# A change to a kernel

A Trainium2 kernel in raw Bass. Each change is traced through the code before it is run; then its result is given, and at the end why.

## The inputs

From the reference program:

~~~python
D_MODEL = 2048
BATCH = 1
SEQ = 256
DEPTH = 1
GRID_W = 64
D_MIX = D_MODEL
NH_A = 4
DH_A = D_MIX // 2 // NH_A
W_A = NH_A * DH_A
NH_B = 8
DH_B = (D_MIX - W_A) // NH_B
W_B = NH_B * DH_B
CHUNK = 64
WIN_ROWS_MAX = 8
WIN_COLS = 16
D_FF = ((8 * D_MODEL // 3 + 255) // 256) * 256
CONV_W = 3
N_MOD = 6
N_GATES = 4 * NH_A
IN_SIZES = (W_A, W_A, W_A, W_A, N_GATES, W_B, W_B, W_B)
IN_COLS = sum(IN_SIZES)
IN_SPLITS = tuple(int(s) for s in np.cumsum(IN_SIZES)[:-1])
EPS = 1e-6
HEAD_DIM = 64
A_Q_HEADS = 16
A_KV_HEADS = 4
A_GROUP = A_Q_HEADS // A_KV_HEADS
WINDOW = 128
B_HEADS = 16
BLOCK = 128
D_FF_2 = ((8 * D_MODEL // 3 + 255) // 256) * 256
A_Q_W = A_Q_HEADS * HEAD_DIM
A_KV_W = A_KV_HEADS * HEAD_DIM
B_W = B_HEADS * HEAD_DIM
IN_SPLITS_2 = (A_Q_W, A_KV_W, A_KV_W, B_W, B_W, B_W, D_MODEL, D_MODEL)
IN_WIDTH = sum(IN_SPLITS_2)
IN_OFFSETS = tuple(int(o) for o in np.cumsum(IN_SPLITS_2)[:-1])
_drawn_inputs = setup_inputs
def setup_inputs(seed=0):
    out = dict(first_inputs(seed))
    for name, value in second_inputs(seed + 1).items():
        if name != "x":
            out[name + "_2"] = value
    return out
def setup_inputs(seed=0):
    import zlib
    import numpy as np
    out = dict(_drawn_inputs(seed))
    spreads = {}
    factors = {'g_norm1': 7.778,
     'g_head_a': 8.0,
     'rpb': 8.0,
     'g_norm2': 7.418,
     'conv_b': 8.0,
     'norm_mix_g_2': 5.243,
     'sink_logits_2': 20.412,
     'norm_ffn_g_2': 4.088,
     'norm_final_g_2': 7.626}
    for name, (base, spread) in spreads.items():
        noise = np.random.default_rng([zlib.crc32(name.encode()), seed]).standard_normal(out[name].shape)
        drawn = base * np.exp(spread * noise) if base else spread * noise
        out[name] = __import__('jax').numpy.asarray(drawn.astype(out[name].dtype))
    for name, factor in factors.items():
        out[name] = (out[name] * factor).astype(out[name].dtype)
    return out
~~~

## The kernel

This version passes the check below. Parts that the changes do not touch are left out, as marked.

~~~python
from contextlib import ExitStack
import concourse.bass as bass
from concourse import mybir
F32 = mybir.dt.float32
F32R = mybir.dt.float32r
I32 = mybir.dt.int32
ALU = mybir.AluOpType
ACT = mybir.ActivationFunctionType
AX_X = mybir.AxisListType.X
P = 128
S = 256
ST = S // P
CW = 512
KB = 2
# ... lines 15 to 19 left out
class Gemm:
# ... lines 21 to 40 left out
    def bank(self, e):
        return (self.chunk0 + e) % 2
    def col(self, i, e):
        return self.col0 + e * self.col_e + i * self.col_i
# ... lines 45 to 68 left out
def two_blocks(nc, x, c, w_ada, b_ada, g_norm1, w_in, b_gates, g_head_a, rpb, w_out, g_norm2, w_up,
# ... lines 70 to 72 left out
    DT = D // P
    F = w_down.shape[1]
    FT = F // P
    HA = b_gates.shape[1] // 4
    DA = g_head_a.shape[1] // HA
    WA = HA * DA
# ... lines 79 to 83 left out
    DB = WA // HB
    HS, HK, DH = 16, 4, 64
    NJ = GR + 2
    w_ada, w_in, w_out, w_up, w_down = w_ada[0], w_in[0], w_out[0], w_up[0], w_down[0]
# ... lines 88 to 94 stand in the diff
        g = Gemm(w, chunks, last.block0 + last.chunks * last.nb if last else 0,
                 last.chunk0 + last.chunks if last else 0, col0, col_e, col_i, rot, k0, kts)
        gemms.append(g)
        return g
    HK1 = DT // 2
    g_in_a0 = gemm(w_in, 3 * WA // CW, kts=HK1)
    g_in_a1 = gemm(w_in, 3 * WA // CW, k0=HK1, kts=HK1)
    g_in_b = gemm(w_in, 3 * WA // CW, col0=GATES0 + 4 * HA)
    g_in_o = gemm(w_in, WA // CW, col0=3 * WA, rot=WA // P // KB)
    g_out = gemm(w_out, D // CW, rot=WA // P // KB)
# ... lines 105 to 114 left out
    ctx = ExitStack()
    def sb(name, shape, dt=F32, scope=ctx):
        return scope.enter_context(nc.sbuf_tensor(name, shape, dt))
    def sem(name):
        return ctx.enter_context(nc.semaphore(name))
    with ctx:
# ... lines 121 to 125 left out
        hcol = sb("hcol", [P, 3, 8])
        bg = sb("bg", [HA, 4])
        raw = sb("raw", [P, RING, KB, CW])
        w_hi = sb("w_hi", [P, RING, KB, CW], F32R)
        w_lo = sb("w_lo", [P, RING, KB, CW], F32R)
# ... lines 131 to 136 stand in the diff
        diag = sb("diag", [P, ST, P])
        vcol = sb("vcol", [P, 3, 104])
        junk = sb("junk", [P, CW])
        mod = sb("mod", [P, 4, DT])
# ... lines 141 to 152 stand in the diff
        ada_ring = sb("ada_ring", [P, AR, ADA_W], scope=s1)
        sel = sb("sel", [HA, HA, P], scope=s1)
        pick = sb("pick", [P, 4 * DT - 1], scope=s1)
        srow = sb("srow", [2 * DT, P], scope=s1)
        mask_f = sb("mask_f", [P, S], scope=s1)
# ... lines 158 to 175 stand in the diff
        na_sc = proj[:, 0, 2 * WA:3 * WA].rearrange("p (b t s) -> p b t s", b=2, t=2)
        na_pt = proj[:, 1, WA:2 * WA].rearrange("p (b t s) -> p b t s", b=2, t=2)
        na_bias = gate2[:, 0:4 * NJ * GW].rearrange(
            "p (b j c) -> p b j c", b=4, j=NJ)
        xt1 = proj[:, :, QB0 + WA:QB0 + 2 * WA].rearrange("p t (b n) -> p b t n", b=2)
        def by_row(a):
            return a.rearrange("p (r c) -> p r c", c=GW)
        def na_out(kp):
            return proj[:, :, QB0 + 2 * kp * DB:QB0 + 2 * (kp + 1) * DB].rearrange("p t (a s) -> p a t s", a=2)
        s1.close()
# ... lines 186 to 191 stand in the diff
        s2.close()
        s3 = ExitStack()
        proj2 = sb("proj2", [P, ST, N_QKV2], scope=s3)
        gates2 = sb("gates2", [P, ST, 2 * D], scope=s3)
        tmp = sb("tmp", [P, 7488], scope=s3)
        sink = sb("sink", [P, HS], scope=s3)
        s3.close()
        s4 = ExitStack()
        m_hi = sb("m_hi", [P, DT, S], F32R, scope=s4)
        m_lo = sb("m_lo", [P, DT, S], F32R, scope=s4)
        s4.close()
        gp = [ctx.enter_context(nc.psum_tensor(f"gp{i}", [P, ST, CW], F32)) for i in range(2)]
        tp = ctx.enter_context(nc.psum_tensor("tp", [P, 4, CW], F32))
# ... lines 205 to 211 left out
        ada_summed = sem("ada_summed")
# ... lines 213 to 216 left out
        in_sum = sem("in_sum")
# ... lines 218 to 243 left out
        xt_ready = sem("xt_ready")
# ... lines 245 to 247 left out
        act_chain = sem("act_chain")
        dve_chain = sem("dve_chain")
        pool_chain = sem("pool_chain")
# ... lines 251 to 256 stand in the diff
        ml_t = sem("ml_t")
        ml_tq = sem("ml_tq")
        ml_s = sem("ml_s")
# ... lines 260 to 263 left out
        ml_den = sem("ml_den")
# ... lines 265 to 406 left out
        def _(sp):
            def load(g, i, e, j):
# ... lines 409 to 412 left out
                sp.dma_start(raw[:, s], g.w[:, g.kt(j):g.kt(j) + KB, bass.ds(g.col(i, e), CW)]
# ... lines 414 to 417 left out
            def load_ada(n, which):
# ... lines 419 to 424 left out
                sp.dma_start(ada1[1 - which][:, n % 4, :],
# ... lines 426 to 433 left out
            prime(g_in_a0)
# ... lines 435 to 438 left out
            for j in range(g_in_a0.nb):
                load(g_in_a0, 0, 1, j)
            for b in range(-1, g_in_a0.chunks * g_in_a0.nb):
                if b >= 4:
                    c_, j = (b + 4) // g_in_a0.nb, b % g_in_a0.nb
                    g, c_ = (g_in_a0, c_) if c_ < g_in_a0.chunks else (g_in_a1, c_ - g_in_a0.chunks)
# ... lines 445 to 466 left out
        def _(pool):
# ... lines 468 to 475 left out
            link(nc.gpsimd.memset(pick[:, 2 * DT - 1:2 * DT], 1.0))
            nc.gpsimd.memset(ones[:, :], 1.0).then_inc(const_ready, 1)
            with nc.allow_non_contiguous_dma(reason="gate columns"):
# ... lines 479 to 484 stand in the diff
            pred(mask_f[:, 0:P], ALU.is_ge, NEG, 0, [[1, P]], -1)
            link(nc.gpsimd.memset(mask_b[:, :], 0.0))
# ... lines 487 to 489 left out
            def ada(a, k, col):
# ... lines 491 to 497 left out
                pool.dma_start(ada_ring[:, s, :], w_ada[k * P:(k + 1) * P, col:col + ADA_W]
# ... lines 499 to 516 left out
            def add_x(g, buf, c_):
                for t in range(ST):
                    pool.wait_ge(drained[t], g.chunk0 + c_ + 1)
                    xs = xres[:, t, c_ * CW:(c_ + 1) * CW]
                    nc.gpsimd.tensor_tensor(xs, xs, buf[:, c_ % 2, t, :], ALU.add).then_inc(x_final, 1)
# ... lines 522 to 530 left out
            for c_ in range(g_in_a1.chunks):
                n1 = min(4 * c_ + 7, IN_A_ADA + AR)
                ada_cols(range(n0, n1))
# ... lines 534 to 541 stand in the diff
                ada_gate(n)
            for n in range(HB):
                window(n)
# ... lines 545 to 561 left out
            pool.dma_start(gate2[:, :], bass.AP(tensor=g_final.tensor, offset=g_final.offset,
                                                ap=[[0, P], [1, D]])).then_inc(gain_landed, 16)
            pool.dma_start(sink[:, :], bass.AP(tensor=sink_logits_2.tensor, offset=sink_logits_2.offset,
# ... lines 565 to 588 left out
            def step_b(i, e, first):
                for t in range(ST):
                    pool.wait_ge(drained[t], g_brb.chunk(i, e) + 1)
                    m = gates2[:, t, bass.ds(g_brb.col(i, e), CW)]
                    nc.gpsimd.tensor_tensor(m, m, gates2[:, t, bass.ds(D + g_brb.col(i, e), CW)],
                                            ALU.add).then_inc(merged, 1)
# ... lines 595 to 598 left out
            pool.dma_start(gate2[:, :], bass.AP(tensor=norm_final_g_2.tensor, offset=norm_final_g_2.offset,
                                                ap=[[0, P], [1, D]])).then_inc(gain_landed, 16)
        @block.scalar
        def _(act):
            link = chain(act_chain, act)
            def split(g, i, e, j):
# ... lines 605 to 608 left out
                nc.scalar.copy(w_hi[:, s], raw[:, s]).then_inc(hi_ready, 1)
# ... lines 610 to 637 left out
            def drain_proj(g, dst, col0):
                def drain(i, e):
                    chunk_done(g, i, e)
                    nc.scalar.copy(dst[:, 0, bass.ds(col0 + i * 2 * CW + e * CW, CW)], gp[g.bank(e)][:, 0, :]
                                   ).then_inc(drained[0], 1)
                return drain
# ... lines 644 to 660 left out
            def high_affine(kps):
                for kp in kps:
# ... lines 663 to 673 left out
                    nc.scalar.copy(h_hi[:, 2 * kp:2 * kp + 2, :], hf[:, kp % 2]).then_inc(h_high, 1)
            def high(g, full0, src):
                for kp in range(NP8):
# ... lines 677 to 679 left out
                    nc.scalar.copy(h_hi[:, 2 * kp:2 * kp + 2, :], src[:, kp % 2]).then_inc(h_high, 1)
            def high_direct(base, kps, dst, scale=None):
                for kp in kps:
                    act.wait_ge(xt_ready, base + kp + 1)
                    src = tp[:, kp % 4, :].rearrange("p (a s) -> p a s", a=2)
                    if scale is None:
                        last = nc.scalar.copy(dst[:, 2 * kp:2 * kp + 2, :], src)
# ... lines 687 to 712 left out
            nc.scalar.copy(vcol[:, 0, :], tp[:, 0, 0:104]).then_inc(vec_ready, 1)
            nc.scalar.copy(vcol[:, 1:3, 0:2 * FT], tp[:, 1:3, 0:2 * FT]).then_inc(vec_ready, 1)
# ... lines 715 to 718 left out
            prime(g_in_a0, (0, 1))
            high_affine((0,))
            prime(g_in_a0, (2,))
            high_affine((1,))
            prime(g_in_a0, (3,))
            high_affine((2, 3))
# ... lines 725 to 731 stand in the diff
                    if c_:
                        split(g_in_a0, c_ // 2, c_ % 2, j)
                    if c_ and j == 3:
# ... lines 735 to 740 left out
            drain_half((g_in_a0.chunks - 1) // 2, (g_in_a0.chunks - 1) % 2)
            high_affine((7,))
            def drain_rest(i, e):
                chunk_done(g_in_a1, i, e)
                c_ = 2 * i + e
                if c_ >= 2:
                    act.wait_ge(in_sum, ST * (c_ - 1))
                for t in range(ST):
                    nc.scalar.copy(partial(e, t), gp[g_in_a1.bank(e)][:, t, :]).then_inc(drained[t], 1)
            def in_a1_each(i, e, j, first):
                if 2 * i + e == 2 and j == 0:
                    act.wait_ge(wg_landed, 32)
                    act.wait_ge(wg_clear, 1)
                    nc.scalar.copy(gate_columns(wg_hi), wg.rearrange("p t (y h) -> p t y h", y=4)
# ... lines 755 to 763 left out
            def bias(n):
                for a in range(2):
                    src = bass.AP(tensor=rpb.tensor, offset=rpb.offset + n * RR * RC
# ... lines 767 to 771 left out
            def mlstm(k):
                if k == 1:
                    act.wait_ge(gt_ready, 1)
                    link(nc.scalar.activation(ga_t[:, 0:2, :], fg, ACT.Abs))
                    link(nc.scalar.activation(ga_t[:, 0:2, :], ga_t[:, 0:2, :], ACT.Exp, scale=-1.0))
                    nc.scalar.activation(ga_t[:, 0:2, :], ga_t[:, 0:2, :], ACT.Ln, bias=1.0).then_inc(gl_ln, 1)
# ... lines 778 to 783 stand in the diff
                if k == ML0 + HA * ML_H + 1:
                    act.wait_ge(ml_ms, 1)
                    nc.scalar.activation(hcol[:, 2, :], hcol[:, 1, :], ACT.Sqrt).then_inc(ml_rms, 1)
                    act.preload_act_table_set("natural_log_exp_and_others")
                h, part = (k - ML0) // ML_H, (k - ML0) % ML_H
                if k < ML0 or h >= HA:
                    return
                if part == 0:
                    act.wait_ge(ml_t, h + 1)
                    nc.scalar.copy(ml_qk[:, 0], tp[:, 0, :].rearrange("p (d s) -> p d s", d=2)).then_inc(ml_tq, 1)
                    nc.scalar.mul(ml_qk[:, 1], tp[:, 1, :].rearrange("p (d s) -> p d s", d=2), DA ** -0.5
                                  ).then_inc(ml_tq, 1)
                if part == 2:
                    act.wait_ge(ml_arg, h + 1)
                    act.wait_ge(gc_ready, 1)
                    for a, n, t, q in ((0, 256, 0, 0), (256, 128, 1, 0), (384, 128, 0, 2), (512, 256, 1, 2)):
                        nc.scalar.activation(ml_e[:, a:a + n], ml_e[:, a:a + n], ACT.Exp,
# ... lines 801 to 807 stand in the diff
                        if 2 * h + t:
                            act.wait_ge(ml_sq, 2 * h + t)
                        else:
                            act.wait_ge(sq_ready, 4 * ST)
                        nc.scalar.activation(junk[:, 0:DA], proj[:, t, h * DA:(h + 1) * DA], ACT.Square,
                                             accum_out=hcol[:, 1, 2 * h + t:2 * h + t + 1]).then_inc(ml_sq, 1)
            stream(g_in_b, drain_proj(g_in_b, proj, QB0), each=at(g_in_b, mlstm), nxt=g_in_o, unrolled=True)
            def neighbours(k):
                n = k
                if 0 <= n < HB:
# ... lines 818 to 820 left out
                    nc.scalar.copy(na_qk[:, n % 2, 1], tp[:, 0, S:2 * S]).then_inc(na_tq, 1)
# ... lines 822 to 831 left out
                if 0 <= n < HB:
# ... lines 833 to 835 left out
                    nc.scalar.copy(na_pt[:, n % 2], tp[:, 2, :].rearrange("p (t s) -> p t s", t=2)
                                   ).then_inc(na_ptc, 1)
                n = k - 3
                if 0 <= n < HB:
                    act.wait_ge(na_o, n + 1)
                    nc.scalar.copy(proj[:, :, QB0 + n * DB:QB0 + (n + 1) * DB].rearrange(
                        "p t (r c) -> p t r c", c=GW), by_row(tp[:, 3, 0:S])[:, :, ::-1].rearrange(
# ... lines 843 to 849 stand in the diff
                for kp in range(4):
                    sl = slice(HB + 2 * kp, HB + 2 * kp + 2)
                    nc.scalar.copy(h_hi[:, sl, :].rearrange("p a (t s) -> p a t s", t=2), na_out(kp)
                                   ).then_inc(na_hi, 1)
# ... lines 854 to 860 stand in the diff
                chunk_done(g_in_o, i, e)
                for t in range(ST):
                    if t:
                        act.wait_ge(drained[t], g_in_o.chunk0 + 1)
                    nc.scalar.activation(og[:, t, CW:2 * CW], gp[g_in_o.bank(e)][:, t, :], ACT.Sigmoid
                                         ).then_inc(drained[t], 1)
            stream(g_in_o, drain_o, each=at(g_in_o, neighbours), nxt=g_out, unrolled=True)
# ... lines 868 to 888 left out
            def drain_u(i, e):
                if e == 0:
                    chunk_done(g_up, i, e)
                    for t in range(ST):
                        act.wait_ge(drained[t], g_up.chunk(i, e))
                        nc.scalar.copy(ff[:, 0, t, :], gp[g_up.bank(e)][:, t, :]).then_inc(drained[t], 1)
# ... lines 895 to 902 left out
            def glu_parts(i):
                act.wait_ge(ff_mul, i + 1)
                nc.scalar.copy(a_hi[:, bass.ds(i * 4, 4), :], g4).then_inc(ff_hi, 1)
# ... lines 906 to 945 left out
            def mixers(k):
                if k < 6:
# ... lines 948 to 950 left out
                    nc.scalar.copy(dst, tp[:, n % 4, :].rearrange("p (a s) -> p a s", a=2)).then_inc(q2_c, 1)
                if SW0 <= k < SK0:
                    h = k - SW0 - 2
                    if 0 <= h < HS:
# ... lines 955 to 957 left out
                        nc.scalar.copy(PTS[h % 4], tp[:, 2, 0:SW_N]).then_inc(sw_ptc, 1)
# ... lines 959 to 970 left out
                    if 0 <= h < HS and h % 2:
                        act.wait_ge(o2_mm, h + 1)
                        nc.scalar.copy(OA[:, h // 8, (h // 2) % 4], tp[:, 3, 0:S]).then_inc(o2_out, 1)
                if SK0 <= k < SK0 + 8:
# ... lines 975 to 977 left out
                    if n < 4:
                        nc.scalar.copy(Q2[:, 2 * n:2 * n + 2], src).then_inc(q2_c, 1)
                    else:
                        nc.scalar.mul(K2[:, 2 * (n - 4):2 * (n - 4) + 2], src, DH ** -0.5).then_inc(q2_c, 1)
                if SK1 <= k < SK_END:
# ... lines 983 to 997 left out
                    if 0 <= h < HS and h % 2:
                        act.wait_ge(o2_mm, HS + h + 1)
                        nc.scalar.copy(OS[:, h // 8, (h // 2) % 4], tp[:, 3, 0:S]).then_inc(o2_out, 1)
            def mixed_high():
                act.wait_ge(o2_out, HS)
                for kp in range(NP8):
                    nc.scalar.copy(h_hi[:, 2 * kp:2 * kp + 2, :], mixer_out(kp)).then_inc(o2_hi, 1)
# ... lines 1005 to 1061 left out
        def _(pe):
            mm = nc.tensor.matmul
# ... lines 1064 to 1161 left out
            for n in SH_PE:
                shift_product(n)
                if n == SH_PE[0]:
                    pe.wait_ge(vec_landed, 10 * 16)
                    for m, r in enumerate((104, 2 * FT, 2 * FT)):
# ... lines 1167 to 1177 left out
            def in_a0_each(i, e, j, first):
                b = (2 * i + e) * g_in_a0.nb + j
# ... lines 1180 to 1183 left out
                if b == g_in_a0.chunks * g_in_a0.nb - 3:
                    scale_sums(1)
                if b == g_in_a0.chunks * g_in_a0.nb - 2:
                    shift_sums(1)
            stream(g_in_a0, h_hi, h_lo, 0, h_pairs(HB_NORM0), each=in_a0_each, unrolled=True)
# ... lines 1189 to 1193 left out
            def mlstm(k):
                if k == 0:
                    pe.wait_ge(wg_split, 1)
                    for kt in range(DT):
                        o = tp[:, 0, 0:S]
                        mm(o, wg_hi[:, kt, :], h_hi[:, kt, :], start=kt == 0, stop=False)
                        mm(o, wg_hi[:, kt, :], h_lo[:, kt, :], start=False, stop=False)
                        last = mm(o, wg_lo[:, kt, :], h_hi[:, kt, :], start=False, stop=kt == DT - 1)
                    last.then_inc(gates_mm, 1)
                if k == 6:
                    pe.wait_ge(em_ready, 1)
                    for t in range(ST):
                        for y in range(4):
                            q = (t * 4 + y) * HA
                            last = nc.tensor.transpose(tp[:, 0, q:q + HA], GTR[:, y, t * P:(t + 1) * P],
                                                       ident[0:HA, 0:HA])
                    last.then_inc(gc_mm, 1)
                h, part = (k - ML0) // ML_H, (k - ML0) % ML_H
                if k < ML0 or h >= HA:
                    return
                if part == 0:
                    if h:
                        pe.wait_ge(ml_h, h)
                    else:
                        pe.wait_ge(gc_ready, 1)
                        pe.wait_ge(in_sum, ST * g_in_a1.chunks)
                    for q in range(2):
                        for d in range(2):
                            for t in range(ST):
                                col = q * WA + h * DA + d * P
                                last = nc.tensor.transpose(tp[:, q, d * S + t * P:d * S + (t + 1) * P],
                                                           proj[:, t, col:col + P], ident[:, :])
                    last.then_inc(ml_t, 1)
                if part == 2:
# ... lines 1228 to 1235 stand in the diff
                            last = mm(tp[:, 3, t * S:(t + 1) * S], ml_qk[:, 1, d, t * P:(t + 1) * P],
                                      ml_qk[:, 0, d, :], start=d == 0, stop=d == 1)
                    last.then_inc(ml_s, 1)
                if part == 5:
                    pe.wait_ge(ml_p, 4 * h + 4)
# ... lines 1241 to 1255 stand in the diff
            stream(g_in_b, h_hi, h_lo, 0, lambda j: None, each=at(g_in_b, mlstm), unrolled=True)
            def neighbours(k):
                n = k
                if 0 <= n < HB:
                    if n == 0:
                        pe.wait_ge(ml_h, HA)
                        pe.wait_ge(ml_den, HA)
                        for t in range(ST):
                            pe.wait_ge(drained[t], g_in_o.chunk0 - 1)
                    else:
                        pe.wait_ge(na_tq, 2 * n)
                    for q in range(2):
                        for t in range(ST):
                            col = QB0 + q * WA + n * DB
                            last = nc.tensor.transpose(tp[:, 0, q * S + t * P:q * S + (t + 1) * P],
                                                       proj[:, t, col:col + DB], ident[:, :])
                    last.then_inc(na_t, 1)
                n = k - 1
                if 0 <= n < HB:
# ... lines 1275 to 1277 left out
                    for t in range(ST):
                        last = mm(tp[:, 1, t * S:(t + 1) * S], na_qk[:, n % 2, 0, t * P:(t + 1) * P],
# ... lines 1280 to 1292 left out
                if 0 <= n < HB:
# ... lines 1294 to 1296 left out
                    else:
                        for t in range(ST):
                            pe.wait_ge(drained[t], g_in_o.chunk0)
                    for kk in range(ST):
                        col = QB0 + 2 * WA + n * DB
                        last = mm(tp[:, 3, 0:S], proj[:, kk, col:col + DB], na_pt[:, n % 2, kk, :],
                                  start=kk == 0, stop=kk == 1)
                    last.then_inc(na_o, 1)
            stream(g_in_o, h_hi, h_lo, 0, lambda j: None, each=at(g_in_o, neighbours), unrolled=True)
# ... lines 1306 to 1310 left out
            def out_each(i, e, j, first):
                if first and j in (1, 2):
                    pe.wait_ge(ml_out, j)
                    transpose_in(HB_ML, (0, 1) if j == 1 else (2, 3), proj, 0)
# ... lines 1315 to 1373 left out
            def mixers(k):
# ... lines 1375 to 1390 left out
                if SW0 <= k < SK0:
# ... lines 1392 to 1414 left out
                    if 0 <= h < HS and h % 2:
                        pe.wait_ge(sw_ptc, h + 1)
                        col = VA2 + (h // (HS // HK)) * DH
                        outputs(0, h // 2, (col, col), (PTS[(h - 1) % 4], PTS[h % 4]))
                if SK0 <= k < SK0 + 8:
# ... lines 1420 to 1424 left out
                    col = (QS2 if n < 4 else KS2) + 2 * (n % 4) * P
# ... lines 1426 to 1430 left out
                if SK1 <= k < SK_END:
# ... lines 1432 to 1445 left out
                    if 0 <= h < HS:
# ... lines 1447 to 1453 left out
                        mm(o[:, S:SW_N], TRI, SP_[:, h % 2, S:SW_N], start=True, stop=True).then_inc(sk_suf, 1)
# ... lines 1455 to 1466 left out
            stream(g_brb, h_hi, h_lo, WA // P, lambda j: pe.wait_ge(o2_lo, g_bra.nb + j + 1), each=merge_each)
# ... lines 1468 to 1491 left out
        def _(dve):
# ... lines 1493 to 1534 left out
            def drain_proj(g, dst, col0):
                def drain(i, e):
                    chunk_done(g, i, e)
                    V.tensor_copy(dst[:, 1, bass.ds(col0 + i * 2 * CW + e * CW, CW)], gp[g.bank(e)][:, 1, :]
                                  ).then_inc(drained[1], 1)
                return drain
# ... lines 1541 to 1591 left out
            def weigh(n, which):
                half, k = n // DT, n % DT
                dve.wait_ge(ada1_landed[4 * which + n % 4], 16 * (n // 4 + 1))
                ring, col = ada1[1 - which][:, n % 4, :], c_act[:, k:k + 1]
# ... lines 1596 to 1604 left out
            def mod_half(half):
# ... lines 1606 to 1608 left out
                V.scalar_tensor_tensor(mod[:, 1, sl], tp[:, 3, HK1:2 * HK1], 1.0,
                                       vcol[:, 0, VC["g1"] + half * HK1:VC["g1"] + (half + 1) * HK1],
                                       ALU.add, ALU.mult).then_inc(mod_ready, 1)
# ... lines 1612 to 1662 left out
            def in_a1_each(i, e, j, first):
# ... lines 1664 to 1666 left out
                if 2 * i + e == 3 and j == 0:
                    dve.wait_ge(wg_high, 1)
                    dve.wait_ge(wg_clear, 2)
                    V.tensor_tensor(gate_columns(wg_lo), wg.rearrange("p t (y h) -> p t y h", y=4),
                                    gate_columns(wg_hi).bitcast(F32), ALU.subtract).then_inc(wg_split, 1)
# ... lines 1672 to 1679 left out
            bf, bb, mf, mb = (ga_t[:, y, :] for y in range(4))
            def mlstm_before(k):
                if k == 1:
                    dve.wait_ge(gates_mm, 1)
                    for y in range(4):
                        last = V.tensor_copy(GTR[:, y, :], tp[32 * y:32 * y + HA, 0, 0:S])
                    link(last)
                    for y in range(4):
                        last = V.tensor_scalar(GTR[:, y, :], GTR[:, y, :], bg[:, y:y + 1], None, ALU.add)
                    last.then_inc(gt_ready, 1)
                h, part = (k - ML0) // ML_H, (k - ML0) % ML_H
                if k >= ML0 and h < HA and part == 2:
# ... lines 1692 to 1694 left out
                    for a, n, q, t0, m in ((0, S, 0, 0, mask_f[:, :]), (S, P, 0, P, mask_f[:, 0:P]),
                                           (S + P, P, 1, 0, mask_b[:, P:S]), (2 * S, S, 1, 0, mask_b[:, :])):
                        last = V.tensor_tensor(ml_e[:, a:a + n], m, tp[:, 2, q * S + t0:q * S + t0 + n],
                                               ALU.subtract)
                    last.then_inc(ml_arg, 1)
            def mlstm_after(k):
                if k == 2:
                    dve.wait_ge(gl_ln, 1)
                    link(V.scalar_tensor_tensor(fg, fg, 0.0, ga_t[:, 0:2, :], ALU.min, ALU.subtract))
                    V.tensor_tensor_scan(bf, GTR[:, 1, :], GTR[:, 1, :], 0.0, ALU.add, ALU.bypass)
                    link(V.tensor_tensor_scan(bb[:, ::-1], GTR[:, 3, ::-1], GTR[:, 3, ::-1], 0.0, ALU.add,
                                              ALU.bypass))
                    link(V.tensor_tensor(ig, ig, ga_t[:, 0:2, :], ALU.subtract))
                if k == 3:
                    V.tensor_tensor_scan(mf, GTR[:, 0, :], GTR[:, 0, :], -3e38, ALU.max, ALU.bypass)
# ... lines 1710 to 1715 stand in the diff
                                  ).then_inc(gc_ready, 1)
                h, part = (k - ML0) // ML_H, (k - ML0) % ML_H
                if k >= ML0 and h < HA and part == 2:
                    for m, (a, n, t, t0) in enumerate(((0, S, 0, 0), (S, P, 1, P), (S + P, P, 0, 0),
                                                       (2 * S, S, 1, 0))):
                        dve.wait_ge(ml_exp, 4 * h + m + 1)
                        V.tensor_tensor(ml_e[:, a:a + n], ml_e[:, a:a + n], tp[:, 3, t * S + t0:t * S + t0 + n],
                                        ALU.mult).then_inc(ml_p, 1)
                if k >= ML0 and h < HA and part == 5:
                    dve.wait_ge(ml_den, h + 1)
                    r = hcol[:, 0, 0:4].rearrange("p (t q) -> p t q", t=ST)
# ... lines 1727 to 1738 stand in the diff
                    dve.wait_ge(ml_sq, 2 * HA)
                    V.tensor_scalar(hcol[:, 1, :], hcol[:, 1, :], 1.0 / DA, EPS, ALU.mult, ALU.add
                                    ).then_inc(ml_ms, 1)
# ... lines 1742 to 1747 left out
            stream(g_in_b, drain_proj(g_in_b, proj, QB0), each=in_b_each, before=at(g_in_b, mlstm_before),
                   nxt=g_in_o, drain_first=True, unrolled=True)
            def neighbours_before(k):
                n = k - 1
                if 0 <= n < HB:
# ... lines 1753 to 1756 left out
                    for t in range(ST):
                        ins = V.tensor_tensor(
                            na_sc[:, n % 2, t].rearrange("p (r c) -> p r c", r=GR),
                            tp[:, 1, t * S:(t + 1) * S].rearrange("p (r c) -> p r c", r=GR),
                            na_bias[:, n % 4, 2 - 2 * t:2 - 2 * t + GR, :], ALU.add)
# ... lines 1762 to 1773 left out
            def na_low():
                for kp in range(4):
                    sl = slice(HB + 2 * kp, HB + 2 * kp + 2)
                    dve.wait_ge(na_hi, kp + 1)
# ... lines 1778 to 1784 stand in the diff
                    for h in (2 * e, 2 * e + 1):
                        ht = proj[:, t, h * DA:(h + 1) * DA]
                        last = V.scalar_tensor_tensor(ht, ht, hcol[:, 2, 2 * h + t:2 * h + t + 1],
                                                      og[:, t, h * DA:(h + 1) * DA], ALU.mult, ALU.mult)
                last.then_inc(ml_out, 1)
            na_after = at(g_in_o, neighbours_after)
            def in_o_each(i, e, j, first):
                k = e * g_in_o.nb + j
                if k in IN_O_ADA:
                    ada2(IN_B_END + IN_O_ADA.index(k))
                na_after(i, e, j, first)
                if k == HB + 4 + LAG:
                    na_low()
# ... lines 1798 to 1804 stand in the diff
                else:
                    gate_heads(1, lambda t: dve.wait_ge(drained[t], g_out.chunk0))
            stream(g_in_o, drain_o, each=in_o_each, before=at(g_in_o, neighbours_before), nxt=g_out,
                   drain_first=True, unrolled=True)
            def drain_gated(g, gate, buf, done0):
                def drain(i, e):
# ... lines 1811 to 1817 left out
                    for t in range(ST):
                        V.tensor_tensor(buf[:, e, t, :], gp[g.bank(e)][:, t, :], gate[:, bass.ds(g.col(i, e), CW)],
                                        ALU.mult).then_inc(drained[t], 1)
                        if own:
                            dve.wait_ge(drained[t], g.chunk0 + c_ + 1)
                            xs = xres[:, t, bass.ds(g.col(i, e), CW)]
                            V.tensor_tensor(xs, xs, buf[:, e, t, :], ALU.add).then_inc(x_final, 1)
# ... lines 1825 to 1854 left out
            def drain_g(i, e):
                if e == 1:
                    chunk_done(g_up, i, e)
                    for t in range(ST):
                        dve.wait_ge(drained[t], g_up.chunk(i, e))
                        V.tensor_copy(ff[:, 1, t, :], gp[g_up.bank(e)][:, t, :]).then_inc(drained[t], 1)
            gt = tp[:, 2:4, :].rearrange("p b (a s) -> p (b a) s", a=2)
            ut = tp[:, 0:2, :].rearrange("p b (a s) -> p (b a) s", a=2)
            def conv(i, half):
                def col(tile, r, f):
                    return vcol[:, tile, bass.ds(i * 4 + (r + f), 1)]
                fs, n0 = (2 * half, 2 * half + 1), 6 * half
                dve.wait_ge(ff_t, i + 1)
                for f in fs:
                    V.tensor_scalar(g4[:, f, :], gt[:, f, :], col(1, FT, f), col(2, FT, f), ALU.mult, ALU.add
                                    ).then_inc(ff_conv, 1)
                for f in fs:
                    dve.wait_ge(ff_conv, i * 12 + (n0 + f % 2 + 1))
                    V.scalar_tensor_tensor(g4[:, f, 1:S], gt[:, f, 0:S - 1], col(1, 0, f), g4[:, f, 1:S],
                                           ALU.mult, ALU.add).then_inc(ff_conv, 1)
                for f in fs:
                    dve.wait_ge(ff_conv, i * 12 + (n0 + f % 2 + 3))
                    V.scalar_tensor_tensor(g4[:, f, 0:S - 1], gt[:, f, 1:S], col(2, 0, f), g4[:, f, 0:S - 1],
                                           ALU.mult, ALU.add).then_inc(ff_conv, 1)
# ... lines 1879 to 1888 left out
            def glu_parts(i):
                dve.wait_ge(ff_hi, i + 1)
                V.tensor_tensor(a_lo[:, bass.ds(i * 4, 4), :], g4, a_hi[:, bass.ds(i * 4, 4), :].bitcast(F32),
                                ALU.subtract).then_inc(ff_lo, 1)
# ... lines 1893 to 2025 left out
            def drain_branch(g, col0):
                def drain(i, e):
                    chunk_done(g, i, e)
                    for t in range(ST):
                        dve.wait_ge(sig_ready, i * 2 * ST + (ST * (g.chunk0 - g_bra.chunk0 + e) + t + 1))
                        gate = gates2[:, t, bass.ds(col0 + g.col(i, e), CW)]
                        V.tensor_tensor(gate, gp[g.bank(e)][:, t, :], gate, ALU.mult).then_inc(drained[t], 1)
# ... lines 2033 to 2040 left out
            def drain_add(g):
                def drain(i, e):
                    chunk_done(g, i, e)
                    for t in range(ST):
                        xs = xres[:, t, bass.ds(g.col(i, e), CW)]
                        V.tensor_tensor(xs, gp[g.bank(e)][:, t, :], xs, ALU.add).then_inc(drained[t], 1)
# ... lines 2047 to 2060 left out
            def swiglu_side(i):
                dve.wait_ge(ff_hi, i + (g_up.chunks // 2 + 1))
                sl = bass.ds(i * 4, 4)
                V.tensor_tensor(a_lo[:, sl, :], tp[:, 0:2, :].rearrange("p b (a s) -> p (b a) s", a=2),
                                a_hi[:, sl, :].bitcast(F32), ALU.subtract).then_inc(ff_lo, 1)
# ... lines 2066 to 2107 left out
~~~

## The check

Each version is built for the chip and then run in the instruction-level simulator with its race detector on. The run must end, and the outputs must be finite and agree with the reference within bounds. A version can fail by a data race, a semaphore race, a deadlock, NaN or inf, wrong values, a read of memory that it has not written, or a refusal by the build. The simulator fills memory that was never written with NaN and refuses most reads of bytes that still belong to an earlier tile.

## Change 1, to the kernel above

~~~diff
--- before.py
+++ after.py
@@ -88,7 +88,9 @@
     w_in_2, w_out_2, w_ffn_in_2, w_ffn_down_2 = w_in_2[0], w_out_2[0], w_ffn_in_2[0], w_ffn_down_2[0]
     w_branch_a_2, w_branch_b_2 = w_branch_a_2[0], w_branch_b_2[0]
     GATES0 = 4 * WA
-    QB0 = GATES0
+    VP = 64
+    W3 = 3 * WA + VP
+    QB0 = W3 + WA
     gemms = []
     def gemm(w, chunks, col0=0, col_e=CW, col_i=2 * CW, rot=0, k0=0, kts=None):
         last = gemms[-1] if gemms else None
@@ -131,6 +133,11 @@
         xres = sb("xres", [P, ST, D])
         h_hi = sb("h_hi", [P, DT, S], F32R)
         h_lo = sb("h_lo", [P, DT, S], F32R)
+        s6 = ExitStack()
+        sel_one = sb("sel_one", [HA, HA, P], F32R, scope=s6)
+        sb("before_m", [P, 512], scope=s6)
+        m_rows = [sb(f"m_rows{n}", [HA, 2 * S], F32R, scope=s6) for n in range(2)]
+        s6.close()
         gate2 = sb("gate2", [P, D])
         ident = sb("ident", [P, P])
         ones = sb("ones", [P, P])
@@ -141,12 +148,12 @@
         sb("to_line", [P, 8])
         VC = {"c": 0, "g1": 16, "g2": 32, "mixg": 48, "ffng": 64, "ghead": 80, "gfin": 88}
         s0 = ExitStack()
-        sb("before_wg", [P, 2 * 7 * WA - 2 * DT * P], scope=s0)
+        sb("before_wg", [P, 2 * (W3 + 4 * WA) - 2 * DT * P], scope=s0)
         wg_hi = sb("wg_hi", [P, DT, P], F32R, scope=s0)
         wg_lo = sb("wg_lo", [P, DT, P], F32R, scope=s0)
         s0.close()
         s1 = ExitStack()
-        proj = sb("proj", [P, ST, 7 * WA], scope=s1)
+        proj = sb("proj", [P, ST, W3 + 4 * WA], scope=s1)
         ada_sum = sb("ada_sum", [P, 6, ADA_W], scope=s1)
         ga1 = ada_sum[:, 0:2, :].rearrange("p a b -> p (a b)")
         acc = ada_sum[:, 2:6, :]
@@ -158,18 +165,25 @@
         mask_b = sb("mask_b", [P, S], scope=s1)
         gcol = sb("gcol", [P, ST, 4, HA], scope=s1)
         nst = sb("nst", [P, 2, 3, 2], scope=s1)
-        ada1 = [proj[:, w, 3 * WA:7 * WA].rearrange("p (s n) -> p s n", s=4) for w in range(2)]
+        ada1 = [proj[:, w, W3:W3 + 4 * WA].rearrange("p (s n) -> p s n", s=4) for w in range(2)]
         vrows = proj[0:104, 1, 1536:1536 + 3 * P].rearrange("p (a b) -> p a b", a=3)
         hf = gate2[:, 0:1024].rearrange("p (b a s) -> p b a s", b=2, a=2)
         wg = gate2[:, 1024:1024 + DT * 4 * HA].rearrange("p (t n) -> p t n", t=DT)
         brow = gate2[0:2 * DT, 1280:1280 + P]
         def partial(e, t):
-            return proj[:, 0, (3 * WA, 6 * WA)[e] + t * CW:(3 * WA, 6 * WA)[e] + (t + 1) * CW]
+            return proj[:, 0, (W3, QB0 + 2 * WA)[e] + t * CW:(W3, QB0 + 2 * WA)[e] + (t + 1) * CW]
+        v1 = proj[:, :, 2 * WA:2 * WA + HA * (DA + 1)].rearrange("p t (h n) -> p t h n", n=DA + 1)
+        def first_proj(c_, t):
+            if c_ < 4:
+                return proj[:, t, c_ * CW:(c_ + 1) * CW]
+            return v1[:, t, 2 * (c_ - 4):2 * (c_ - 3), 0:DA]
+        def as_proj(c_, a):
+            return a if c_ < 4 else a.rearrange("p (h n) -> p h n", n=DA)
         def gate_columns(w):
             return w[:, :, :].rearrange("p t (y h) -> p t y h", y=4)[:, :, :, 0:HA]
         accf = acc.rearrange("p a b -> p (a b)")
-        ml_qk = proj[:, 0, 3 * WA:4 * WA].rearrange("p (q d s) -> p q d s", q=2, d=2)
-        ml_e = proj[:, 1, 3 * WA:3 * WA + 768]
+        ml_qk = proj[:, 0, W3:W3 + WA].rearrange("p (q d s) -> p q d s", q=2, d=2)
+        ml_e = proj[:, 1, W3:W3 + 768]
         GTR = gate2[0:HA, 0:1024].rearrange("p (y s) -> p y s", y=4)
         ga_t = gate2[0:HA, 1024:2048].rearrange("p (y s) -> p y s", y=4)
         na_qk = proj[:, 0, WA:2 * WA].rearrange("p (b q s) -> p b q s", b=2, q=2)
@@ -186,6 +200,7 @@
         s2 = ExitStack()
         a_hi = sb("a_hi", [P, FT, S], F32R, scope=s2)
         a_lo = sb("a_lo", [P, FT, S], F32R, scope=s2)
+        sb("before_ff", [P, 2 * VP], scope=s2)
         ff = sb("ff", [P, 2, ST, CW], scope=s2)
         hf_ff = ff[:, 0].rearrange("p b (a s) -> p b a s", a=2)
         g4 = ff[:, 1].rearrange("p t (a s) -> p (t a) s", a=2)
@@ -251,6 +266,8 @@
         gt_ready = sem("gt_ready")
         gl_ln = sem("gl_ln")
         gm_ready = sem("gm_ready")
+        mr_ready = sem("mr_ready")
+        sel_ready = sem("sel_ready")
         em_ready = sem("em_ready")
         gc_mm = sem("gc_mm")
         gc_ready = sem("gc_ready")
@@ -479,6 +496,7 @@
                 pool.dma_start(wg, w_in.rearrange("(t p) n -> p t n", p=P)[:, :, GATES0:GATES0 + 4 * HA]
                                ).then_inc(wg_landed, 16)
                 pool.dma_start(bg[:, :], b_gates[0].rearrange("(y h) -> h y", h=HA)).then_inc(wg_landed, 16)
+            nc.gpsimd.memset(v1[:, :, :, DA:DA + 1], 1.0)
             link(nc.gpsimd.memset(sel[:, :, :], 0.0))
             pred(sel[:, :, :], ALU.not_equal, 1.0, 0, [[-1, HA], [0, P]], 1)
             link(nc.gpsimd.memset(mask_f[:, :], 0.0))
@@ -534,8 +552,8 @@
                 n0 = n1
                 for t in range(ST):
                     pool.wait_ge(drained[t], g_in_a1.chunk0 + c_ + 1)
-                    o = proj[:, t, c_ * CW:(c_ + 1) * CW]
-                    nc.gpsimd.tensor_tensor(o, o, partial(c_ % 2, t), ALU.add).then_inc(in_sum, 1)
+                    o = first_proj(c_, t)
+                    nc.gpsimd.tensor_tensor(o, o, as_proj(c_, partial(c_ % 2, t)), ALU.add).then_inc(in_sum, 1)
             ada_cols(range(n0, PART2B))
             n0 = IN_B_END + AR - PART2B
             for n in range(n0):
@@ -725,7 +743,8 @@
             def drain_half(i, e):
                 chunk_done(g_in_a0, i, e)
                 for t in range(ST):
-                    nc.scalar.copy(proj[:, t, bass.ds(g_in_a0.col(i, e), CW)], gp[g_in_a0.bank(e)][:, t, :]
+                    c_ = 2 * i + e
+                    nc.scalar.copy(first_proj(c_, t), as_proj(c_, gp[g_in_a0.bank(e)][:, t, :])
                                    ).then_inc(drained[t], 1)
             for c_ in range(g_in_a0.chunks):
                 for j in range(g_in_a0.nb):
@@ -778,6 +797,11 @@
                 if k == 4:
                     act.wait_ge(gm_ready, 1)
                     nc.scalar.activation(fg, fg, ACT.Exp, scale=-1.0).then_inc(em_ready, 1)
+                    nc.scalar.copy(m_rows[0][:, :], ga_t[:, 2:4, :].rearrange("p y s -> p (y s)")
+                                   ).then_inc(mr_ready, 1)
+                if k == 7:
+                    act.wait_ge(gc_mm, 1)
+                    nc.scalar.copy(sel_one[:, :, :], sel[:, :, :]).then_inc(sel_ready, 1)
                 if k == ML0 + (HA - 1) * ML_H + 3:
                     for n in range(4):
                         bias(n)
@@ -801,7 +825,7 @@
                                              bias=gcol[:, t, q, h:h + 1]).then_inc(ml_exp, 1)
                 if part == 5:
                     act.wait_ge(ml_num, h + 1)
-                    nc.scalar.activation(hcol[:, 0, 0:4], tp[:, 2, 0:4], ACT.Abs).then_inc(ml_den, 1)
+                    nc.scalar.activation(hcol[:, 0, 0:4], tp[:, 0:4, DA], ACT.Abs).then_inc(ml_den, 1)
                 if part == 6:
                     act.wait_ge(ml_h, h + 1)
                     for t in range(ST):
@@ -843,7 +867,7 @@
                         "p (t r) c -> p t r c", t=ST)).then_inc(na_stored, 1)
                 if k == HB + 4:
                     na_high()
-            og = proj[:, :, 3 * WA:4 * WA]
+            og = proj[:, :, W3:W3 + WA]
             def na_high():
                 act.wait_ge(na_stored, HB)
                 act.wait_ge(block_used, g_in_o.block0 + HB + 4)
@@ -854,7 +878,7 @@
                 for t in range(ST):
                     act.wait_ge(drained[t], g_in_o.chunk0 + 1)
                     nc.scalar.activation(og[:, t, 0:CW], og[:, t, 0:CW], ACT.Sigmoid).then_inc(ml_rms, 1)
-            copy_o = drain_proj(g_in_o, proj, 3 * WA)
+            copy_o = drain_proj(g_in_o, proj, W3)
             def drain_o(i, e):
                 if e == 0:
                     return copy_o(i, e)
@@ -1228,8 +1252,10 @@
                     if h:
                         pe.wait_ge(ml_den, h)
                         pe.wait_ge(ml_p, 4 * h)
-                    for q in range(2):
-                        mm(tp[:, 2, q * S:(q + 1) * S], sel[:, h, :], ga_t[:, 2 + q, :], start=True, stop=True)
+                    pe.wait_ge(mr_ready, 2)
+                    pe.wait_ge(sel_ready, 1)
+                    for n in range(2):
+                        mm(tp[:, 2, :], sel_one[:, h, :], m_rows[n][:, :], start=n == 0, stop=n == 1)
                     pe.wait_ge(ml_tq, 2 * h + 2)
                     for t in range(ST):
                         for d in range(2):
@@ -1241,15 +1267,9 @@
                     terms = {(0, 0): ((0, 0),), (1, 0): ((P, 0), (S, 1)),
                              (0, 1): ((S + P, 0), (2 * S, 1)), (1, 1): ((2 * S + P, 1),)}
                     for (t, q), parts in terms.items():
-                        for rhs_n in range(2):
-                            for m, (a, ks) in enumerate(parts):
-                                lhs = ml_e[:, a:a + P]
-                                se = dict(start=m == 0, stop=m == len(parts) - 1)
-                                if rhs_n == 0:
-                                    mm(tp[:, t, q * DA:(q + 1) * DA], lhs,
-                                       proj[:, ks, 2 * WA + h * DA:2 * WA + (h + 1) * DA], **se)
-                                else:
-                                    last = mm(tp[:, 2, 2 * t + q:2 * t + q + 1], lhs, ones[:, 0:1], **se)
+                        for m, (a, ks) in enumerate(parts):
+                            last = mm(tp[:, 2 * t + q, 0:DA + 1], ml_e[:, a:a + P], v1[:, ks, h, :],
+                                      start=m == 0, stop=m == len(parts) - 1)
                     last.then_inc(ml_num, 1)
             def at(g, part):
                 return lambda i, e, j, first: part((2 * i + e) * g.nb + j)
@@ -1710,6 +1730,10 @@
                     link(V.tensor_tensor_scan(mb[:, ::-1], GTR[:, 2, ::-1], GTR[:, 2, ::-1], -3e38, ALU.max,
                                               ALU.bypass))
                     V.tensor_tensor(fg, ga_t[:, 0:2, :], ga_t[:, 2:4, :], ALU.add).then_inc(gm_ready, 1)
+                if k == 5:
+                    dve.wait_ge(mr_ready, 1)
+                    V.tensor_tensor(m_rows[1][:, :], ga_t[:, 2:4, :].rearrange("p y s -> p (y s)"),
+                                    m_rows[0][:, :].bitcast(F32), ALU.subtract).then_inc(mr_ready, 1)
                 if k == 6:
                     dve.wait_ge(gc_mm, 1)
                     V.tensor_copy(gcol[:, :, :, :].rearrange("p t y h -> p (t y h)"), tp[:, 0, 0:ST * 4 * HA]
@@ -1727,12 +1751,12 @@
                     link(V.tensor_tensor(r, r, gcol[:, :, 1:4:2, h], ALU.max))
                     link(V.reciprocal(r, r))
                     for t in range(ST):
-                        last = V.tensor_scalar(proj[:, t, h * DA:(h + 1) * DA], tp[:, t, 0:DA],
+                        last = V.tensor_scalar(proj[:, t, h * DA:(h + 1) * DA], tp[:, 2 * t, 0:DA],
                                                hcol[:, 0, 2 * t:2 * t + 1], None, ALU.mult)
                     link(last)
                     for t in range(ST):
                         ht = proj[:, t, h * DA:(h + 1) * DA]
-                        last = V.scalar_tensor_tensor(ht, tp[:, t, DA:2 * DA], hcol[:, 0, 2 * t + 1:2 * t + 2],
+                        last = V.scalar_tensor_tensor(ht, tp[:, 2 * t + 1, 0:DA], hcol[:, 0, 2 * t + 1:2 * t + 2],
                                                       ht, ALU.mult, ALU.add)
                     last.then_inc(ml_h, 1)
                 if k == ML0 + HA * ML_H:
@@ -1778,7 +1802,7 @@
                     V.tensor_tensor(h_lo[:, sl, :].rearrange("p a (t s) -> p a t s", t=2), na_out(kp),
                                     h_hi[:, sl, :].bitcast(F32).rearrange("p a (t s) -> p a t s", t=2),
                                     ALU.subtract).then_inc(na_lo, 1)
-            og = proj[:, :, 3 * WA:4 * WA]
+            og = proj[:, :, W3:W3 + WA]
             def gate_heads(e, ready):
                 for t in range(ST):
                     ready(t)
@@ -1798,7 +1822,7 @@
                     dve.wait_ge(ml_rms, 1)
                     link(V.reciprocal(hcol[:, 2, :], hcol[:, 2, :]))
                     gate_heads(0, lambda t: dve.wait_ge(ml_rms, 2 + t))
-            copy_o = drain_proj(g_in_o, proj, 3 * WA)
+            copy_o = drain_proj(g_in_o, proj, W3)
             def drain_o(i, e):
                 if e == 0:
                     copy_o(i, e)
~~~

### Trace

1. Hunks in order.
 - `VP = 64`, `W3 = 3*WA + VP`, `QB0 = W3 + WA`: every proj column from 3072 up moves by 64.
 - `s6`: `sel_one`, `before_m`, `m_rows[0..1]`, laid where `gate2` follows.
 - `before_wg` and `proj` widen; `ada1`, `partial`, `ml_qk`, `ml_e`, `og` and `copy_o` follow W3.
 - `v1`, `first_proj`, `as_proj`: V as four heads of 257 columns.
 - `before_ff`, 128 elements ahead of `ff`.
 - Semaphores `mr_ready` and `sel_ready`.
 - Pool: memset of the ones columns; the `in_sum` add goes through `first_proj`.
 - ACT: `drain_half` destination, m copy at k=4, `sel_one` copy at k=7, Abs over `tp[:, 0:4, DA]`.
 - PE: two F32R matmuls for m; part 5 with 257 columns into four banks.
 - DVE: m low part at k=5; head outputs from banks 2t and 2t+1.

2. Layout of proj. WA=1024, DA=256, HA=4. v1 spans 2048..3076 and W3=3136, so 60 columns stay free. QB0=4160 and the row is 7232 wide. wg starts at 2*7232-4096=10368, which is row 1, column 3136=W3, and ends at 14464, the end of proj. It still coincides with `ada1[0]`'s destination row w=1 and does not touch v1. `partial(1, t)` starts at 6208 and ends at 7232. The shifted users keep their relative overlaps.

3. Shapes of the split V. Chunk 4 gives `v1[:, t, 0:2, 0:DA]`, [P,2,256]; chunk 5 gives heads 2 and 3. `a.rearrange("p (h n) -> p h n", n=DA)` on 512 columns gives the same shape. In `drain_half`, i=2, e=0 gives c_=4, and chunks 0..3 use the same columns as before. The Pool add uses the same function, in place, so it meets the same bytes.

4. Who writes the ones column, and is it ordered before PE? `nc.gpsimd.memset(v1[:, :, :, DA:DA + 1], 1.0)` covers both t and all heads, at columns 2304, 2561, 2818 and 3075. It carries no increment of its own. `drain_half` and the add write only `0:DA`, so nothing overwrites the ones. `vrows` ends at column 1920. PE waits `in_sum` at `ST * g_in_a1.chunks` = 12 in part 0 of head 0; those increments are on later Pool instructions. The Trainium skill, in its GPSIMD reference, says a core starts the next instruction after its own share of the last, and completion needs all eight cores. A later Pool completion therefore covers the memset. Closed.

5. The s6 overlay. sel_one has 512 elements per partition, before_m 512, each m_rows 512: 2048 in all, equal to gate2. Thus sel_one is `gate2[0:4, 0:512]` = GTR rows y=0,1; m_rows[0] is 1024:1536 = `ga_t[:, 0:2]`; m_rows[1] is 1536:2048 = `ga_t[:, 2:4]`.

6. Does the k=4 copy destroy live bf and bb? They are last read by `V.tensor_tensor(fg, ga_t[:, 0:2, :], ga_t[:, 2:4, :], ALU.add).then_inc(gm_ready, 1)`, and ACT waits `gm_ready` 1 first. At k=5 DVE waits `mr_ready` 1, then computes `ga_t[:, 2:4]` minus hi onto exactly the same bytes, element for element. ACT's read of m has completed by that same wait. The subtraction raises mr_ready to 2. PE waits for 2, and both increments are ordered, so no ambiguity exists. hi plus lo restores m closely with a 0/1 selector.

7. Does the k=7 copy destroy live GTR? PE's transposes read all of GTR and end in `gc_mm`; ACT waits `gc_mm` 1. DVE's scans of GTR precede `gm_ready`, which ACT saw at k=4. `sel` is Pool's, built early; ACT waits `in_sum` in `drain_rest`, whose Pool increments come later in Pool order. The source is ordered as in step 4.

8. Deadlock? PE k=6 needs `em_ready` (ACT k=4), which needs `gm_ready` (DVE k=3). ACT k=7 needs PE k=6. PE part 2 needs `sel_ready` and `mr_ready` 2. PE part 0 waits `gc_ready`, which needs k=6 on DVE, and DVE k=5 precedes that. The value of ML0 is not printed, but PE part 2 at k=ML0+2 waits only for work that does not depend on it, provided ML0 places part 2 after k=6. Part 0's existing `gc_ready` wait implies such a placement. No cycle is seen.

9. Does the neighbour bias overwrite sel_one or m_rows[0] too early? `na_bias` covers `gate2[:, 0:1536]` (4*6*64), so it now covers bytes that PE reads in every head. ACT calls `bias(n)` at k=ML0+3*ML_H+3. One step earlier, in part 2 of h=3, ACT runs `act.wait_ge(ml_arg, h + 1)` with value 4. ml_arg 4 comes after DVE read `tp[:, 2, ...]`, the output of the m matmuls. DVE's wait is among left-out lines, but those matmuls bear no increment; the printed signal after them is `ml_s` on a later matmul. PE completes matmuls in program order, so the last read of sel_one and m_rows[0] precedes the load. Closed on that chain.

10. Operand legality of the new m matmul. Stationary [4,128] and moving [4,512], both F32R, both written by instructions with F32R outputs (ACT copy, DVE subtract). Output `tp[:, 2, :]` is 512 fp32, one bank. Start on n=0 and stop on n=1 accumulate hi and lo.

11. Part 5 banks. (t,q) go to banks 0, 2, 1, 3, each 257 fp32 columns inside 512. Bank 3 held scores: PE waits `ml_p` 4h+4, DVE's last read of it. Bank 2 held m: read before `ml_arg`, which precedes ml_p. Banks 0 and 1 held q and k: ACT's reads end at `ml_tq` 2h+2, awaited in part 2. Each bank holds one group, so a start flag clears no other group's bits. For t=1, q=0 the two parts (P,0) and (S,1) accumulate in bank 2.

12. Readers of the four banks. ACT reads column 256 of banks 0..3 after `ml_num`; the order 2t+q matches `hcol` and the `(t q)` view. The Trainium skill says trn2 allows one instruction to read several PSUM banks. DVE waits `ml_den` h+1 before reading, so ACT and DVE do not collide. PE's next tp write is part 0 of the next head, after `ml_h` h, or `neighbours` k=0 after `ml_h` HA; part 2 follows in PE order. Banks 2 and 3, now read by DVE until ml_h, are covered by the same wait. Each DVE instruction has one PSUM tensor. The removed `ones[:, 0:1]` matmuls leave no wait behind; `ml_num` remains on the last matmul.

13. Later overlays. a_hi and a_lo take 22528 elements; `before_ff` 128 equals the growth of proj, so ff keeps its position relative to ada_ring. `ada_ring` moves upward by 128 while a_lo is filled in ascending order, so nothing in it is overwritten by an earlier chunk. `na_sc` overwrites V of row 0 only after neighbours begins, past the last `ml_num`.

14. Space. s1 grows by 512 bytes per partition, s2 likewise, s3 not at all. AR, RING and some allocations are left out, so the total cannot be formed. This remains the open point.

15. Weighing. The riskiest access is the bias load over sel_one and m_rows[0], closed by `act.wait_ge(ml_arg, h + 1)` one step earlier. Values, banks and semaphores hold in the printed lines. The remaining doubt is the small growth in SBUF and unseen lines that might use the old column numbers. The forecast is a pass.

Verdict before the run: it passes the check (chance of passing: 84 in 100).

### Result

The version passed the check. It also gave the right result on a Trainium2 chip.

## Why change 1 passed

A near version failed with a data race:

~~~text
RaceCondition: Single-core race (core 0)
WRITE(ff) without proper synchronization with prior op WRITE(ada_ring) that updates ada_landed1 to 528, but this WRITE only waited on ada_landed1 >= 512. The prior op is SDMA packets on SWDGE queue 0 (qPoolDynamic) engines 0,1,2,3,4,5,6,7,8,9,10,11,12,13,14,15 (#102 on engine 0).
Prior Instruction I-2156 :  PL DMACopy wait:S[ada_summed]>=96 out=[dt.float32@ada_ring_set+1024:[[3072, 128], [1, 1024]]] in=[dt.float32@in_w_ada_dram_set+11264:[[12288, 128], [1, 1024]]] queue=qPoolDynamic mode=Copy oob_is_err=True cce_op=AluOpType.bypass single_packet=False ant_dge_precooked=False  update:S[ada_landed1]+=16
[cut]
~~~

From that version to this one:

~~~diff
--- before.py
+++ after.py
@@ -201,4 +201,5 @@
         a_hi = sb("a_hi", [P, FT, S], F32R, scope=s2)
         a_lo = sb("a_lo", [P, FT, S], F32R, scope=s2)
+        sb("before_ff", [P, 2 * VP], scope=s2)
         ff = sb("ff", [P, 2, ST, CW], scope=s2)
         hf_ff = ff[:, 0].rearrange("p b (a s) -> p b a s", a=2)
~~~

The place that the near version broke is the overlay of `ff` on `ada_ring`. Both scopes are closed and reused, so only columns and waits separate them. `proj` grows to 2*7232 = 14464 elements per partition; with the 6144 of `ada_sum`, `ada_ring` starts at 20608, taking the two scopes to start at one base. The message's row of 3072 and offset 1024 give three slots of 1024, so slot 1 is 21632 to 22656 and slot 2 starts at 22656.

`a_hi` and `a_lo` fill 22528. Without `sb("before_ff", [P, 2 * VP], scope=s2)`, `ff` starts at 22528 and covers slot 1's last 128 columns. The near version's message shows exactly that pair: the DMA into `ada_ring_set+1024` lifts `ada_landed1` to 528, while the write of `ff` waited only for 512. With the pad, `ff` starts at 22656, at slot 2. Before the change the same boundary held: 14336 + 6144 + 2048 = 22528.

The deciding rule comes from the message and the code: a write over a DMA's destination must be ordered after that DMA's completion, for instance by a wait for its full count. The Trainium skill's DMA page likewise accepts only the full count as landed. Which `ff` write raced is not printed. The near version on a chip: not run.

The trace in hindsight. Step 13 decided it: `before_ff` equals the growth of `proj`, so "ff keeps its position relative to ada_ring". It did not name slot 1 or `ada_landed1`, which is why the position matters. Step 2 is false in "ada1[0]'s destination row w=1": `ada1[w]` views `proj[:, w, ...]`, so row 1 is `ada1[1]`. Step 8 inferred the placement of ML0 from a wait, and step 9 left DVE's wait unseen; the pass settles both for this build. Step 14's space doubt is settled too. Step 15 ranked the bias load of step 9 as riskiest; it has no run of its own.

To carry over. When a tile under a reused scope grows, recompute where each later tile of both scopes falls, down to the ring slot. Check that the wait guarding each overlap covers that slot's last DMA count.
